# A change to a kernel

A Trainium2 kernel in Tile. Each change is traced through the code before it is run; then its result is given, and at the end why.

## The inputs

From the reference program:

~~~python
D_MODEL = 1024
BATCH = 1
SEQ = 512
DEPTH = 2
N_MIXERS = 2
DN_HEADS = 8
DN_HEAD_DIM = 128
DN_INNER = DN_HEADS * DN_HEAD_DIM
DN_CONV = 4
DN_CHUNK = 64
DN_IN_COLS = 4 * DN_INNER + 2 * DN_HEADS
CV_WIDTH = 31
MEM_LEN = 256
XA_HEADS = 4
XA_HEAD_DIM = D_MODEL // XA_HEADS
D_FF = 4 * D_MODEL
N_DN_LAYERS = (DEPTH + 1) // 2
N_CV_LAYERS = DEPTH // 2
RMS_EPS = 1e-6
LN_EPS = 1e-5
kernel_name = "hybrid_deltanet_conformer_xattn_trunk"
_drawn_inputs = setup_inputs
def setup_inputs(seed: int = 0) -> dict:
    key = jax.random.key(seed)
    ks = jax.random.split(key, 32)
    f32 = jnp.float32
    def nrm(k, shape, scale):
        return jax.random.normal(k, shape, f32) * scale
    def gain(k, shape):
        return 1.0 + 0.02 * jax.random.normal(k, shape, f32)
    dt = jax.random.uniform(ks[6], (N_DN_LAYERS, DN_HEADS), f32, 1e-3, 1e-1)
    return {
        "x": jax.random.normal(ks[0], (BATCH, SEQ, D_MODEL), f32),
        "mem": jax.random.normal(ks[1], (BATCH, MEM_LEN, D_MODEL), f32),
        "dn_norm": gain(ks[2], (N_DN_LAYERS, D_MODEL)),
        "dn_w_in": nrm(ks[3], (N_DN_LAYERS, D_MODEL, DN_IN_COLS), D_MODEL ** -0.5),
        "dn_w_conv": nrm(ks[4], (N_DN_LAYERS, DN_CONV, 3 * DN_INNER), DN_CONV ** -0.5),
        "dn_a_log": jnp.log(jax.random.uniform(ks[5], (N_DN_LAYERS, DN_HEADS), f32, 1.0, 16.0)),
        "dn_dt_bias": dt + jnp.log(-jnp.expm1(-dt)),
        "dn_out_norm": gain(ks[7], (N_DN_LAYERS, DN_HEAD_DIM)),
        "dn_w_out": nrm(ks[8], (N_DN_LAYERS, DN_INNER, D_MODEL), DN_INNER ** -0.5),
        "cv_norm": gain(ks[9], (N_CV_LAYERS, D_MODEL)),
        "cv_w_pw1": nrm(ks[10], (N_CV_LAYERS, D_MODEL, 2 * D_MODEL), D_MODEL ** -0.5),
        "cv_b_pw1": nrm(ks[11], (N_CV_LAYERS, 2 * D_MODEL), 0.02),
        "cv_w_dw": nrm(ks[12], (N_CV_LAYERS, CV_WIDTH, D_MODEL), CV_WIDTH ** -0.5),
        "cv_b_dw": nrm(ks[13], (N_CV_LAYERS, D_MODEL), 0.02),
        "cv_ln_g": gain(ks[14], (N_CV_LAYERS, D_MODEL)),
        "cv_ln_b": nrm(ks[15], (N_CV_LAYERS, D_MODEL), 0.02),
        "cv_w_pw2": nrm(ks[16], (N_CV_LAYERS, D_MODEL, D_MODEL), D_MODEL ** -0.5),
        "cv_b_pw2": nrm(ks[17], (N_CV_LAYERS, D_MODEL), 0.02),
        "xa_norm": gain(ks[18], (DEPTH, D_MODEL)),
        "xa_mem_norm": gain(ks[19], (DEPTH, D_MODEL)),
        "xa_w_q": nrm(ks[20], (DEPTH, D_MODEL, D_MODEL), D_MODEL ** -0.5),
        "xa_w_kv": nrm(ks[21], (DEPTH, D_MODEL, 2 * D_MODEL), D_MODEL ** -0.5),
        "xa_w_o": nrm(ks[22], (DEPTH, D_MODEL, D_MODEL), D_MODEL ** -0.5),
        "mlp_norm": gain(ks[23], (DEPTH, D_MODEL)),
        "mlp_w_up": nrm(ks[24], (DEPTH, D_MODEL, D_FF), D_MODEL ** -0.5),
        "mlp_w_down": nrm(ks[25], (DEPTH, D_FF, D_MODEL), D_FF ** -0.5),
        "final_norm": gain(ks[26], (D_MODEL,)),
    }
def setup_inputs(seed=0):
    import zlib
    import numpy as np
    out = dict(_drawn_inputs(seed))
    spreads = {}
    factors = {'dn_norm': 2.832,
     'dn_out_norm': 4.828,
     'cv_norm': 7.231,
     'cv_b_pw1': 7.209,
     'cv_b_dw': 3.95,
     'cv_ln_g': 6.89,
     'cv_ln_b': 7.95,
     'cv_b_pw2': 4.931,
     'xa_norm': 8.0,
     'xa_mem_norm': 8.0,
     'final_norm': 2.812}
    for name, (base, spread) in spreads.items():
        noise = np.random.default_rng([zlib.crc32(name.encode()), seed]).standard_normal(out[name].shape)
        drawn = base * np.exp(spread * noise) if base else spread * noise
        out[name] = __import__('jax').numpy.asarray(drawn.astype(out[name].dtype))
    for name, factor in factors.items():
        out[name] = (out[name] * factor).astype(out[name].dtype)
    return out
~~~

## The kernel

This version passes the check below. Parts that the changes do not touch are left out, as marked.

~~~python
from contextlib import ExitStack
import concourse.bass as bass
import concourse.tile as tile
from concourse import mybir
from concourse.masks import make_identity
from concourse._compat import with_exitstack
F32 = mybir.dt.float32
F32R = mybir.dt.float32r
AF = mybir.ActivationFunctionType
ALU = mybir.AluOpType
AX = mybir.AxisListType
P = 128
NT = 512
NTAP = 5
KT = 8
EPS = 1e-6
LN_EPS = 1e-5
_VECS = ["dn_norm", "cv_norm", "xa_norm0", "xa_norm1", "xa_mem0", "xa_mem1", "mlp_norm0", "mlp_norm1",
         "ln_g", "ln_b", "b_pw2", "b_dw"]
OFF = {n: 8 * i for i, n in enumerate(_VECS)}
_o = 8 * len(_VECS)
OFF["b_pw1"] = _o
# ... lines 23 to 29 left out
NPRM = _o
NVEC = 8 * len(_VECS)
@with_exitstack
def tile_trunk(ctx, tc, xT, memT, prm_d, adt_d, bdw_d, tap_d, fin_d, w_ab, w_kq, w_v, w_z, w_dno, w_pw1, w_pw2,
               w_q, w_k, w_vv, w_o, w_up, w_dn, yT):
    nc = tc.nc
    pe, act, dve, pool = nc.tensor, nc.scalar, nc.vector, nc.gpsimd
    cp = ctx.enter_context(tc.tile_pool(name="cp", bufs=1))
    wp = ctx.enter_context(tc.tile_pool(name="wp", bufs=2))
    fsp = ctx.enter_context(tc.tile_pool(name="fsp", bufs=3))
    up = ctx.enter_context(tc.tile_pool(name="up", bufs=NSLOT))
    sp = ctx.enter_context(tc.tile_pool(name="sp", bufs=13))
    psp = ctx.enter_context(tc.tile_pool(name="psp", bufs=8, space=bass.MemoryType.PSUM))
    cnt = [0]
    def nm(s):
        cnt[0] += 1
        return f"{s}_{cnt[0]}"
    def slot(dt=F32, s="u", shape=(P, NT)):
        return up.tile(list(shape), dt, tag="u", name=nm(s))
    def psum(s="ps"):
        return psp.tile([P, NT], F32, tag="ps", name=nm(s))
    def small(n, s="sm"):
        return sp.tile([P, n], F32, tag="sm", name=nm(s))
    def const(shape, s, dt=F32):
        return cp.tile(list(shape), dt, tag=s, name=s)
    def tt(e, o, a, b, op):
        return e.tensor_tensor(out=o, in0=a, in1=b, op=op)
    def stt(o, a, s, b, op0, op1):
        return dve.scalar_tensor_tensor(out=o, in0=a, scalar=s, in1=b, op0=op0, op1=op1)
    def ts(e, o, a, s1, op0, s2=None, op1=None):
        if op1 is None:
            e.tensor_scalar(out=o, in0=a, scalar1=s1, scalar2=None, op0=op0)
        else:
            e.tensor_scalar(out=o, in0=a, scalar1=s1, scalar2=s2, op0=op0, op1=op1)
    def c4(t):
        return t.rearrange("p (c i) -> p c i", c=4)
    def over_i(t4, n=P):
        return t4.unsqueeze(2).to_broadcast([P, t4.shape[1], n])
    def over_c(t, n=4):
        return t.unsqueeze(1).to_broadcast([P, n, t.shape[1]])
    prm = const([P, NPRM], "prm")
    def pc(name, i=0):
        return prm[:, OFF[name] + i:OFF[name] + i + 1]
    def load_x(then=None):
        r = []
        for t in range(KT):
            h = slot(s="x")
            nc.sync.dma_start(out=h, in_=xT[t * P:(t + 1) * P, :])
            r.append(h)
            if then and t in then:
                then[t]()
        return r
    nc.sync.dma_start(out=prm[:, 0:NVEC], in_=prm_d[:, 0:NVEC])
    raw0 = wp.tile([P, 1024], F32, tag="raw", name="raw0", bufs=NRAW)
    def piece(e, i):
        e.dma_start(out=raw0[:, i * 256:(i + 1) * 256], in_=w_kq[0][:, i * 256:(i + 1) * 256])
    piece(act, 0)
    wab = slot(s="wab")[:, 0:P]
    xin = load_x({0: lambda: nc.sync.dma_start(out=wab, in_=w_ab), 2: lambda: piece(nc.sync, 2), 4: lambda: piece(nc.sync, 3)})
    adt = const([P, 16], "adt")
    ident = const([P, P], "ident")
    make_identity(nc, ident)
    ones = const([P, P], "ones")
    pool.memset(ones, 1.0)
    warm = psum("warm")
    for i in range(WARM):
        pe.matmul(warm[:, 0:P], ones, ones, start=True, stop=True)
    tri_le = const([P, P], "tri_le")
    pool.affine_select(out=tri_le, in_=ones, pattern=[[1, P]], compare_op=ALU.is_ge, fill=0.0,
                       base=0, channel_multiplier=-1)
    tri_gt = const([P, P], "tri_gt")
    pool.affine_select(out=tri_gt, in_=ones, pattern=[[-1, P]], compare_op=ALU.is_gt, fill=0.0,
                       base=0, channel_multiplier=1)
    ident_r = const([P, P], "ident_r", F32R)
    act.copy(ident_r, ident)
    piece(act, 1)
    later = const([P, P], "later", F32R)
    ts(pool, later, tri_le, 1.0, ALU.subtract, 1e30, ALU.mult)
    tri_mid = const([P, P], "tri_mid")
    ts(pool, tri_mid, tri_le, tri_le[:, 63:64], ALU.subtract)
    ind = const([P, 4], "ind")
    headm = const([P, 8], "headm")
    eps_rms = const([P, 1], "eps_rms")
    pool.memset(eps_rms, EPS)
    eps_ln = const([P, 1], "eps_ln")
    pool.memset(eps_ln, LN_EPS)
    order, srcs = [], {}
    def plan(key, src, n=2):
        srcs[key] = src
        for hf in range(n):
            order.append((key, hf))
    def plan_kv(layer, lo=0, hi=8):
        for i in range(lo, hi):
            if i < 4:
                plan(("K", layer, i), w_k[layer, i])
            else:
                plan(("V", layer, i - 4), w_vv[layer, i - 4])
    def plan_x(layer):
        for h in range(4):
            plan(("xq", layer, h), w_q[layer, h])
        for h in range(4):
            plan(("xo", layer, h), w_o[layer, h])
    def plan_mlp(layer, last=False):
        for kind, g in MLP_ORDER:
            if last and (kind, g) == ("dn", 3):
                break
            for i in range(4):
                plan((kind, layer, g * 4 + i), (w_up if kind == "up" else w_dn)[layer, g * 4 + i])
    for kind, gq in DN_ORDER:
        for i in range(2):
            j = gq * 2 + i
# ... lines 141 to 157 left out
    plan_x(1)
    plan_mlp(1, True)
    ws = {"next": 0, "split": 0, "load": 1, "raw": {0: raw0}, "hl": {}}
    def wload():
        u = ws["load"]
        key, hf = order[u]
        ws["load"] += 1
        raw = wp.tile([P, 1024], F32, tag="raw", name=nm("raw"), bufs=NRAW)
        nc.sync.dma_start(out=raw, in_=srcs[key][:, hf * 1024:(hf + 1) * 1024])
        ws["raw"][u] = raw
    def wsplit():
# ... lines 169 to 173 left out
        h = wp.tile([P, 1024], F32R, tag="wh", name=nm("wh"), bufs=NW)
        lo = wp.tile([P, 1024], F32R, tag="wl", name=nm("wl"), bufs=NW)
        ins = [act.copy(h, raw)]
        if u < 4:
            tc.keep_in_program_order(ins[0])
        (kind, i, *j), hf = order[u]
        gp = kind == "pw1" and 2 * i + hf > 6 or j and kind == "K" and i == 1 and hf == 0
        ins.append(tt(pool if gp else dve, lo, raw, h.bitcast(F32), ALU.subtract))
        if not gp:
            ws["ins"] = ins[1]
# ... lines 184 to 186 left out
    def wnext(key, hf):
        i = ws["next"]
        assert order[i] == (key, hf), (order[i], key, hf)
        while ws["load"] < min(i + NRAW + 2, len(order)):
            wload()
        while ws["split"] < min(i + (NW if i > 1 else 1 + i), len(order)):
            wsplit()
        ws["next"] += 1
        return ws["hl"].pop(i)
    def mm3(ps, wk, xk, first, last):
        (wh, wl), (xh, xl) = wk, xk
        pe.matmul(ps, wh, xh, start=first, stop=False)
        pe.matmul(ps, wh, xl, start=False, stop=False)
        pe.matmul(ps, wl, xh, start=False, stop=last)
    def wk(w, k):
        c = slice(k * P, (k + 1) * P)
        return w[0][:, c], w[1][:, c]
    def proj(w, xs, ps, k0=0, k1=KT):
        for k in range(k0, k1):
            mm3(ps, wk(w, k), xs[k], k == 0, k == KT - 1)
    def halves(key, hf, xs, reg, name, cut=4):
        st = {}
        def first():
            st["w"] = wnext(key, hf)
            reg[name] = psum("h")
            proj(st["w"], xs, reg[name], 0, cut)
        return [first, lambda: proj(st["w"], xs, reg[name], cut, 8)]
    def proj_moving(w, hf, q, xs, pss, cs_=None):
        for c, ps in enumerate(pss):
            if cs_ is not None and c not in cs_:
                continue
            cs = slice(c * P, (c + 1) * P)
            for kk in range(2):
                k = q * 4 + hf * 2 + kk
                xh, xl = xs[k]
                s = slice(kk * 512, (kk + 1) * 512)
                pe.matmul(ps, xh[:, cs], w[0][:, s], start=k == 0, stop=False)
                pe.matmul(ps, xh[:, cs], w[1][:, s], start=False, stop=False)
                pe.matmul(ps, xl[:, cs], w[0][:, s], start=False, stop=k == KT - 1)
    def split(src, s):
        h = slot(F32R, s + "h")
        act.copy(h, src)
        lo = slot(F32R, s + "l")
        tt(dve, lo, src, h.bitcast(F32), ALU.subtract)
        return h, lo
    urgent = []
    def run(mains, sides):
        last = max(int(k[0]) for k in sides) + 1
        for i in range(max(len(mains), last)):
            low = ws.get("ins")
            if i < len(mains):
                mains[i]()
            with ExitStack() as stack:
                if low is not None and i > FENCE:
                    stack.enter_context(tc.issue_after(low.ins))
                for k in sorted(k for k in sides if k[0] == i):
                    for f in sides[k]:
                        urgent.clear()
                        f()
                        if urgent and i > FENCE:
                            stack.enter_context(tc.issue_after(urgent[-1].ins))
    class Sides(dict):
        def at(self, i, rank, f, *a):
            self.setdefault((i, rank), []).append(lambda: f(*a))
    def diag2(v, n):
        vh = sp.tile([P, n], F32R, tag="sm", name=nm("vh"))
        dve.tensor_copy(vh, v)
        vl = small(n, "vl")
        tt(dve, vl, v, vh.bitcast(F32), ALU.subtract)
        r = []
        for x in (vh.bitcast(F32), vl):
            d = slot(F32R, "dg")[:, 0:n * P]
            tt(dve, d.rearrange("p (c i) -> p c i", c=n), over_c(ident, n), over_i(x), ALU.mult)
            r.append(d)
        return r
    def spread2(ps, dg):
        for i in range(2):
            pe.matmul(ps, later, dg[i], start=i == 0, stop=i == 1)
    def root_table():
        tc.keep_in_program_order(act.activation(small(1), eps_ln, AF.Sqrt))
    class Norm:
        def __init__(self, gname, eng=None, two=True):
            self.eng, self.two = eng or pool, two
            self.g, self.acc, self.xs, self.n = gname, None, [], 0
        def add(self, t, h):
            self.parts(t, h)
            self.square(h)
        def parts(self, t, h, pin=lambda i: i):
            xh = slot(F32R, "xh")
            pin(act.activation(xh, h, AF.Copy, scale=pc(self.g, t)))
            xl = slot(F32R, "xl")
            pin(stt(xl, h, pc(self.g, t), xh.bitcast(F32), ALU.mult, ALU.subtract))
            self.xs.append((xh, xl))
        def square(self, h):
            sq = slot(s="sq")
            ins = act.activation(sq, h, AF.Square)
            self.n += 1
            if self.acc is None:
                self.acc = sq
            else:
                tt(dve if self.n == KT else self.eng, self.acc, self.acc, sq, ALU.add)
            return ins
        def stat(self):
            ps = psum("ssq")
            for c in range(4):
                cs = slice(c * P, (c + 1) * P)
                ins = pe.matmul(ps[:, c:c + 1], self.acc[:, cs], ones[:, 0:1], start=True, stop=True)
                if not self.two:
                    tc.keep_in_program_order(ins)
            sd = small(4, "sd")
            act.activation(sd, ps[:, 0:4], AF.Sqrt, bias=eps_rms, scale=1.0 / 1024)
            self.tok = small(4, "rstd")
            dve.reciprocal(self.tok, sd)
            if self.two:
                self.dg = diag2(self.tok, 4)
                return
            self.dg = slot(s="dg")
            tt(dve, c4(self.dg), over_c(ident), over_i(self.tok), ALU.mult)
        def spread(self):
            ps2 = psum("rb")
            if self.two:
                spread2(ps2, self.dg)
            else:
                pe.matmul(ps2, ones, self.dg, start=True, stop=True)
            self.rb = slot(s="rb")
            act.copy(self.rb, ps2)
    def keepc(n, s):
        return cp.tile([P, n], F32, tag=s, name=s)
    def hcv(t, gq, c):
        return t.rearrange("p (h c) -> p h c", c=4)[:, 4 * gq:4 * gq + 4, c]
    class DeltaNet:
        def __init__(self, norm):
            self.n, self.xs = norm, norm.xs
            for n, s in ((64, "abt"), (32, "beta"), (32, "g"), (96, "egd"), (32, "sek"), (32, "nk"),
                         (32, "s_all"), (32, "sdec"), (32, "s_neg"), (32, "sdec_neg"), (32, "ssq"), (4, "tok")):
                setattr(self, s, keepc(n, s))
            self.V = cp.tile([P, P], F32R, tag="gsum", name="gsum")
            self.L = {}
            for s in ("DtM", "KT", "Kt", "Ai", "QT", "BT", "U", "VT", "VB", "Z", "OG", "ps", "M"):
                setattr(self, s, {})
            self.DB, self.fs = {}, {}
            self.S = [None, None]
        def gates(self):
# ... lines 330 to 334 left out
            for c in range(4):
                pe.transpose(ps_t[:, c * 32:(c + 1) * 32], ab[0:32, c * P:(c + 1) * P], ident[0:32, 0:32])
            abt, beta, g = self.abt, self.beta, self.g
            abp = ps_t[:, 0:128].rearrange("p (c x) -> p x c", c=4)
# ... lines 339 to 341 left out
            def hc3(t):
                return t.rearrange("p (h c) -> p h c", c=4)
# ... lines 344 to 347 left out
            y = small(32)
            act.activation(y, nx, AF.Exp)
            e1 = small(32)
            act.activation(e1, abt[:, 0:32], AF.Exp, scale=-1.0)
            ea = small(8)
            act.activation(ea, adt[:, 0:8], AF.Exp)
            den = small(32)
            ts(dve, den, y, 2.0, ALU.add)
            rc = small(32)
            dve.reciprocal(rc, den)
# ... lines 358 to 361 left out
            p = small(32)
            ts(dve, p, s2, 1.0 / 15, ALU.mult)
            for n in (13, 11, 9, 7, 5, 3):
                stt(p, p, 1.0 / n, s2, ALU.add, ALU.mult)
            lg = small(32)
            stt(lg, p, 1.0, s_, ALU.add, ALU.mult)
            mx = small(32)
            ts(dve, mx, xx, 0.0, ALU.max)
            spl = small(32)
            stt(spl, lg, -2.0, mx, ALU.mult, ALU.subtract)
            tt(dve, hc3(g), hc3(spl), over_i(ea, 4), ALU.mult)
            self.grep = slot(s="grep")[:, 0:P]
            dve.tensor_copy(self.grep.rearrange("p (a x) -> p a x", a=4), over_c(g))
            e2 = small(32)
            ts(dve, e2, e1, 1.0, ALU.add)
            dve.reciprocal(beta, e2)
        def decay_const(self, gq):
            if gq == 0:
                tc.keep_in_program_order(dve.tensor_reduce(out=ind, in_=ident.rearrange("p (x c) -> p c x", c=4),
                                                           op=ALU.add, axis=AX.X))
                hx = small(32)
                dve.tensor_reduce(out=hx, in_=ident.rearrange("p (x c) -> p x c", c=4), op=ALU.add, axis=AX.X)
                dve.tensor_reduce(out=headm, in_=hx.rearrange("p (a h) -> p h a", h=8), op=ALU.add, axis=AX.X)
                self.R = slot(F32R, "R")
                pool.tensor_copy(c4(self.R)[64:128], over_i(ind)[64:128])
            self.L[gq] = slot(F32R, "L")
            pool.tensor_copy(c4(self.L[gq])[0:64], over_i(headm[:, 4 * gq:4 * gq + 4])[0:64])
        def decay_sums(self):
            ps = psum("ct")
            pe.matmul(ps[:, 0:P], self.grep, tri_mid, start=True, stop=True)
            v = self.V
            act.copy(v, ps[:, 0:P])
            for a in (1, 3):
                rs = slice(32 * a, 32 * a + 32)
                tt(dve, v[rs], ps[rs, 0:P], v[rs].bitcast(F32), ALU.subtract)
            urgent.append(tt(dve, c4(self.R)[0:64], over_c(v.bitcast(F32))[0:64], over_i(ind)[0:64], ALU.mult))
        def decay_in(self, gq):
            urgent.append(stt(c4(self.L[gq])[64:128], over_c(self.V.bitcast(F32))[64:128], -1.0,
                over_i(headm[:, 4 * gq:4 * gq + 4])[64:128], ALU.mult, ALU.mult))
        def decay(self, hs):
            if 0 in hs:
                ps_g = psum("gsum")
                pe.matmul(ps_g[:, 0:32], ones, self.g, start=True, stop=True)
                pe.matmul(ps_g[:, 32:64], tri_gt, self.g, start=True, stop=True)
                pe.matmul(ps_g[:, 64:96], tri_le, self.g, start=True, stop=True)
                act.activation(self.egd, ps_g[:, 0:96], AF.Exp)
            for h in hs:
                ps = psum("dt")
                pe.matmul(c4(ps), ident_r, over_c(later), start=True, stop=False)
                pe.matmul(ps, self.L[h // 4][:, h % 4 * P:h % 4 * P + P], self.R, start=False, stop=True)
                dt = slot(s="dt")
                act.activation(dt, ps, AF.Exp)
                self.DtM[h] = dt
        def conv_raw(self, ps):
            raw = wp.tile([P, 542], F32, tag="cv", name=nm("cv"), bufs=NCV)
            pool.memset(raw[:, 0:3], 0.0)
            tt(dve, raw[:, 3:515], ps, self.n.rb, ALU.mult)
            return raw
        def conv_taps(self, raw, ti, npool):
            w = [pc("w_conv", ti * 4 + j) for j in range(4)]
            a = slot(s="cva")
            act.activation(a, raw[:, 0:512], AF.Copy, scale=w[0])
            for j in range(1, 4):
                if j <= npool:
                    b = slot(s="cvq")
                    act.activation(b, raw[:, j:j + 512], AF.Copy, scale=w[j])
                    tt(pool, a, a, b, ALU.add)
                else:
                    stt(a, raw[:, j:j + 512], w[j], a, ALU.mult, ALU.add)
            return a
        def silu(self, d, key):
            act.activation(d[key], d[key], AF.Silu)
        def ev_k(self, h):
            self.KT[h] = self.conv_taps(self.conv_raw(self.ps.pop(("k", h))), 8 + h, CONV_K)
        def ev_q(self, h):
            self.M["q", h] = self.conv_taps(self.conv_raw(self.ps.pop(("q", h))), h, CONV_Q)
        def k2(self, h):
            hc = slice(h * 4, h * 4 + 4)
            gq = h // 4
            kT = self.KT[h]
            ps = psum("kt")
            for c in range(4):
                pe.transpose(ps[:, c * P:(c + 1) * P], kT[:, c * P:(c + 1) * P], ident)
            psg = psum("G")
            for c in range(4):
                cs = slice(c * P, (c + 1) * P)
                pe.matmul(psg[:, cs], kT[:, cs], kT[:, cs], start=True, stop=True)
            sqk = slot(s="sqk")
            act.activation(sqk, ps, AF.Square)
            kt = slot(s="kt")
            act.copy(kt, ps)
            self.Kt[h] = kt
            bt0 = self.BT[h] = slot(s="bt")
            tt(dve, bt0, psg, self.DtM[h], ALU.mult)
            ssk = small(4)
            dve.tensor_reduce(out=ssk, in_=c4(sqk), op=ALU.add, axis=AX.X)
            ts(dve, self.sek[:, hc], ssk, EPS, ALU.add)
            rk = small(4)
            dve.reciprocal(rk, self.sek[:, hc])
            tt(dve, self.s_all[:, hc], rk, self.beta[:, hc], ALU.mult)
            tt(pool, c4(bt0), c4(bt0), over_i(self.s_all[:, hc]), ALU.mult)
        def q2(self, h):
            hc = slice(h * 4, h * 4 + 4)
            kT, qT = self.KT[h], self.M.pop(("q", h))
            ps = psum("ai")
            for c in range(4):
                cs = slice(c * P, (c + 1) * P)
                pe.matmul(ps[:, cs], kT[:, cs], qT[:, cs], start=True, stop=True)
            sqq = slot(s="sqq")
            act.activation(sqq, qT, AF.Square)
# ... lines 472 to 476 left out
        def q3(self, h):
            hc = slice(h * 4, h * 4 + 4)
            sqq = self.M.pop(("sqq", h))
            ps = psum("ssq")
            for c in range(4):
                pe.matmul(ps[:, c:c + 1], sqq[:, c * P:(c + 1) * P], ones[:, 0:1], start=True, stop=True)
            ts(dve, self.ssq[:, hc], ps[:, 0:4], EPS, ALU.add, EPS * P, ALU.mult)
        def fs_in(self, h):
            gq, bt, n = h // 4, c4(self.BT[h]), h % 4 * 4
            if gq not in self.DB:
                self.DB[gq] = fsp.tile([P, 1024], F32, tag="fs", name=nm("DB"))
                pool.memset(self.DB[gq], 0.0)
            db = self.DB[gq].rearrange("p (i n) -> p i n", n=32)
            for b in range(4):
                bs = slice(32 * b, 32 * b + 32)
                (dve.tensor_copy if gq else act.copy)(db[bs, :, n:n + 4], bt[bs, :, bs].rearrange("p c i -> p i c"))
        def fs_begin(self, gq):
            X = fsp.tile([P, 1024], F32, tag="fs", name=nm("X"))
            pool.memset(X, 0.0)
            pool.memset(X[:, 0:1024:33], 1.0)
            FT = fsp.tile([P, 1024], F32, tag="fs", name=nm("FT"))
            dve.transpose(out=FT, in_=self.DB.pop(gq))
            self.fs[gq] = FT, X
        def fs_steps(self, gq, j0, j1):
            B3, X3 = [t.rearrange("p (i j) -> p i j", j=32) for t in self.fs[gq]]
            for j in range(j0, min(j1, 31)):
                n, w = 31 - j, j + 1
                tmp = slot(s="fst")
                t3 = tmp[:, 0:n * w].rearrange("p (i j) -> p i j", j=w)
                tt(dve, t3, B3[:, w:32, j:w].to_broadcast([P, n, w]),
                   X3[:, j:w, 0:w].to_broadcast([P, n, w]), ALU.mult)
                tt(dve, X3[:, w:32, 0:w], X3[:, w:32, 0:w], t3, ALU.subtract)
        def fs_end(self, gq):
            t = fsp.tile([P, 1024], F32, tag="fs", name=nm("UB"))
            dve.transpose(out=t, in_=self.fs[gq][-1])
            self.fs[gq] = t.rearrange("p (i n) -> p n i", n=32)
        def mg_pre(self, h):
            u0, bt = slot(s="u0"), self.BT.pop(h)
            pool.memset(u0, 0.0)
            for b in range(4):
                bs = slice(32 * b, 32 * b + 32)
                pool.memset(c4(bt)[bs, :, bs], 0.0)
            self.M[h] = u0, bt
        def mg_a(self, h):
            (u0, bt), n = self.M[h], slice(h % 4 * 4, h % 4 * 4 + 4)
            for b in range(4):
                bs = slice(32 * b, 32 * b + 32)
                (act.copy if b % 2 else dve.tensor_copy)(c4(u0)[bs, :, bs], self.fs[h // 4][bs, n, :])
            x0 = slot(s="x0")
            dve.transpose(out=x0, in_=u0)
            self.M[h] = u0, x0, bt
        def mg_w(self, h):
            u0, x0, bt = self.M[h]
            ps = psum("mg")
            for c in range(4):
                pe.matmul(c4(ps)[:, c, 0:96], bt[:, c * P:(c + 1) * P], c4(x0)[:, c, 0:96], start=True, stop=True)
            w = slot(s="w")
            act.activation(c4(w)[:, :, 0:96], c4(ps)[:, :, 0:96], AF.Copy, scale=-1.0)
            self.M[h] = u0, u0, w, 1
        def mg_y(self, h):
# ... lines 537 to 541 left out
            for c in range(4):
                pe.matmul(c4(ps)[0:r, c, cs], c4(w)[k, c, 0:r], c4(y)[k, c, cs], start=True, stop=True)
            if n < 3:
                y = slot(s="y")
                act.copy(c4(y)[0:r, :, 32 * n + 32:128], c4(ps)[0:r, :, 32 * n + 32:128])
            tt(dve, c4(u0)[0:r, :, cs], c4(u0)[0:r, :, cs], c4(ps)[0:r, :, cs], ALU.add)
            self.M[h] = u0, y, w, n + 1
        def mg_end(self, h):
            self.mg_y(h)
            self.U[h] = self.M.pop(h)[0]
        def ev_v(self, h):
            self.M["v", h] = self.conv_raw(self.ps.pop(("v", h)))
        def tap_v(self, h):
            self.VT[h] = self.conv_taps(self.M.pop(("v", h)), 16 + h, CONV_V[h])
        def norm_k(self, gq):
            hs = slice(16 * gq, 16 * gq + 16)
            act.activation(self.nk[:, hs], self.sek[:, hs], AF.Sqrt)
            tt(dve, self.sdec[:, hs], self.s_all[:, hs], self.egd[:, 32 + 16 * gq:48 + 16 * gq], ALU.mult)
            for a, b in ((self.s_neg, self.s_all), (self.sdec_neg, self.sdec)):
                act.activation(a[:, hs], b[:, hs], AF.Copy, scale=-1.0)
        def v2(self, gq, c):
            ps = psum("vt")
            for i in range(4):
                pe.transpose(ps[:, i * P:(i + 1) * P], self.VT[4 * gq + i][:, c * P:(c + 1) * P], ident)
            vb = slot(s="vb")
            tt(dve, c4(vb), c4(ps), over_i(hcv(self.nk, gq, c)), ALU.mult)
            self.VB[gq, c] = vb
        def mm_z(self, gq, u, half):
            q, hf = u // 2, u % 2
            if u == 0 and half == 0:
                self.ps["z"] = [psum("z") for _ in range(4)]
            if half == 0:
                self.M["wz"] = wnext(("z", gq * 2 + q), hf)
            proj_moving(self.M["wz"], hf, q, self.xs, self.ps["z"], (0, 1) if half == 0 else (2, 3))
        def ev_z(self, gq):
            for c in range(4):
                z = slot(s="z")
                act.activation(z, self.ps["z"][c], AF.Silu, scale=self.tok[:, c:c + 1])
                self.Z[gq, c] = z
        def rec(self, gq, c, step):
# ... lines 582 to 584 left out
            M = self.M
            def egt(h):
                return self.egd[:, 64 + 4 * h + c:65 + 4 * h + c]
            if step == 0:
                r = self.VB[gq, c]
                if c > 0:
                    ps = psum("kS")
                    for i, h, isl in hs:
                        pe.matmul(ps[:, isl], self.KT[h][:, cs], self.S[gq][:, isl], start=True, stop=True)
                    r = slot(s="r")
                    for i, h, isl in hs:
                        urgent.append(stt(r[:, isl], ps[:, isl], egt(h), self.VB[gq, c][:, isl], ALU.mult, ALU.subtract))
                    if c < 3:
                        Se = slot(s="Se")
                        for i, h, isl in hs:
                            act.activation(Se[:, isl], self.S[gq][:, isl], AF.Copy, scale=egl[:, 4 * h + c:4 * h + c + 1])
                        M["Se"] = Se
                M["r"] = r
            elif step == 1:
                ps = psum("vn")
                for i, h, isl in hs:
                    pe.matmul(ps[:, isl], self.U[h][:, cs], M["r"][:, isl], start=True, stop=True)
                if c < 3:
                    M["vnd"] = vnd = slot(s="vnd")
                    urgent.append(tt(dve, c4(vnd), c4(ps), over_i(hcv(self.sdec_neg if c else self.sdec, gq, c)), ALU.mult))
                M["vn"] = vn = slot(s="vn")
                for i, h, isl in hs:
                    act.activation(vn[:, isl], ps[:, isl], AF.Copy,
                                   scale=(self.s_neg if c else self.s_all)[:, 4 * h + c:4 * h + c + 1])
            else:
                S0 = self.S[gq]
                if c < 3:
                    ps = psum("S")
                    for i, h, isl in hs:
                        pe.matmul(ps[:, isl], self.Kt[h][:, cs], M["vnd"][:, isl], start=True, stop=True)
                    S1 = slot(s="S")
                    if c == 0:
                        act.copy(S1, ps)
                    else:
                        urgent.append(tt(dve, S1, M["Se"], ps, ALU.add))
                    self.S[gq] = S1
                o = None
                if c > 0:
                    ps = psum("qS")
                    for i, h, isl in hs:
                        pe.matmul(ps[:, isl], self.QT[h][:, cs], S0[:, isl], start=True, stop=True)
                    o = slot(s="oq")
                    for i, h, isl in hs:
                        act.activation(o[:, isl], ps[:, isl], AF.Copy, scale=egt(h))
                pso = psum("o")
                for i, h, isl in hs:
                    pe.matmul(pso[:, isl], self.Ai[h][:, cs], M["vn"][:, isl], start=True, stop=True)
                M["o", gq, c] = pso, o
        def o_gate(self, gq, c):
# ... lines 639 to 651 left out
        def o_norm(self, gq):
            me = small(16)
            stt(me.rearrange("p (c h) -> p c h", h=4), self.M.pop(("ms", gq)).rearrange("p (c h) -> p c h", h=4), 1.0 / P,
                self.ssq[:, 16 * gq:16 * gq + 16].rearrange("p (h c) -> p c h", c=4), ALU.mult, ALU.add)
            sd = small(16)
            tc.keep_in_program_order(act.activation(sd, me, AF.Sqrt))
            rc = small(16)
            dve.reciprocal(rc, sd)
            for c in range(4):
                og = c4(self.OG[gq, c])
                tt(dve if c == 3 else pool, og, og, over_i(rc[:, 4 * c:4 * c + 4]), ALU.mult)
        def head_out(self, h):
            ps = psum("ogT")
            for c in range(4):
                cs = slice(c * P, (c + 1) * P)
                pe.transpose(ps[:, cs], self.OG[h // 4, c][:, (h % 4) * P:(h % 4 + 1) * P], ident)
            oh = slot(F32R, "oh")
            act.activation(oh, ps, AF.Copy, scale=pc("out_norm"))
            ol = slot(F32R, "ol")
            stt(ol, ps, pc("out_norm"), oh.bitcast(F32), ALU.mult, ALU.subtract)
            return oh, ol
    mem = {}
    def mem_load():
        mem["m"] = []
        for j in range(4):
            m = slot(s="mem")
            nc.sync.dma_start(out=m, in_=memT[j])
            mem["m"].append(m)
    def mem_square(j):
        sq = slot(s="msq")
        act.activation(sq, mem["m"][j], AF.Square)
        if j == 0:
            mem["acc"] = sq
        else:
            tt(pool, mem["acc"], mem["acc"], sq, ALU.add)
    def mem_stat():
        ps = psum("mssq")
        for mt in range(2):
            for i in range(2):
                o = i * 256 + mt * P
                pe.matmul(ps[:, mt:mt + 1], mem["acc"][:, o:o + P], ones[:, 0:1], start=i == 0, stop=i == 1)
        sd = small(2, "msd")
        act.activation(sd, ps[:, 0:2], AF.Sqrt, bias=eps_rms, scale=1.0 / 1024)
        mem["tok"] = keepc(2, "mtok")
        dve.reciprocal(mem["tok"], sd)
        for k in ("m", "acc"):
            del mem[k]
    def mem_diag():
        act.copy(later, ones)
        mem["dg"] = diag2(mem["tok"], 2)
    def mem_spread():
        ps = psum("mrs")
        spread2(ps[:, 0:256], mem.pop("dg"))
        mem["rs"] = slot(s="mrs")
        act.copy(mem["rs"][:, 0:256], ps[:, 0:256])
    def mem_gain(layer, half):
        gn = f"xa_mem{layer}"
        if half == 0:
            mem["xs"] = []
        for j in (2 * half, 2 * half + 1):
            if layer == 1:
                m = mem["m"][j].rearrange("p (k t) -> p k t", k=2)
                tt(dve, m, m, over_c(mem["rs"][:, 0:256], 2), ALU.mult)
            mh = slot(F32R, "mh")
            ml = slot(F32R, "ml")
            for i in range(2):
                ks = slice(i * 256, (i + 1) * 256)
                src = mem["m"][j][:, ks]
                g = pc(gn, 2 * j + i)
                act.activation(mh[:, ks], src, AF.Copy, scale=g)
                stt(ml[:, ks], src, g, mh[:, ks].bitcast(F32), ALU.mult, ALU.subtract)
                mem["xs"].append((mh[:, ks], ml[:, ks]))
    KV = {}
    def kv_unit(layer, u):
        if u == 0:
            KV[layer] = ([], {})
        K, V = KV[layer]
        if u < 8:
            if u % 2 == 0:
                mem["ps"] = psum("K")
            hf = u % 2
            proj(wnext(("K", layer, u // 2), hf), mem["xs"], mem["ps"][:, hf * 256:(hf + 1) * 256])
            if hf == 1 and layer == 1:
                kh, kl = slot(F32R, "Kh"), slot(F32R, "Kl")
                act.copy(kh, mem["ps"])
                tt(dve, kl, mem["ps"], kh.bitcast(F32), ALU.subtract)
                K.append((kh, kl))
            elif hf == 1:
                kf = slot(s="kf")
                mem["kf"] = tt(dve, kf.rearrange("p (k t) -> p k t", k=2), mem["ps"].rearrange("p (k t) -> p k t", k=2),
                               over_c(mem["rs"][:, 0:256], 2), ALU.mult)
                K.append(split(kf, "K"))
        else:
# ... lines 745 to 753 left out
    def v_ev(layer, g):
        V = KV[layer][1]
        for mt in range(2):
            r, ps = mem["tok"][:, mt:mt + 1], mem["ps"][mt]
            vh, vl = slot(F32R, "Vh"), slot(F32R, "Vl")
            if layer == 1:
                act.copy(vh, ps)
                tt(dve, vl, ps, vh.bitcast(F32), ALU.subtract)
            else:
                act.activation(vh, ps, AF.Copy, scale=r)
                stt(vl, ps, r, vh.bitcast(F32), ALU.mult, ALU.subtract)
            V[mt, g] = vh, vl
    def xattn(layer, norm, hres, nxt):
        K, V = KV[layer]
        xs = norm.xs
        st = {}
        def q_mm(m):
            st["ps", m] = psum("q")
            proj(wnext(("xq", layer, m // 2), m % 2), xs, st["ps", m])
        def q_ev(m):
            qf = slot(s="qf")
            stt(qf, st.pop(("ps", m)), 1.0 / 16, norm.rb, ALU.mult, ALU.mult)
            st["q", m] = split(qf, "q")
        def sc(h):
            pr = []
            kh, kl = K[h]
            for tp in range(2):
                ps = psum("sc")
                mxn = small(2)
                for i in range(2):
# ... lines 784 to 786 left out
                    for d in range(2):
                        ks = slice(d * 256, (d + 1) * 256)
                        qh, ql = st["q", 2 * h + d]
                        pe.matmul(o, qh[:, t_], kh[:, ks], start=d == 0, stop=False)
                        pe.matmul(o, qh[:, t_], kl[:, ks], start=False, stop=False)
                        pe.matmul(o, ql[:, t_], kh[:, ks], start=False, stop=d == 1)
                dve.tensor_reduce(out=mxn, in_=ps.rearrange("p (t m) -> p t m", t=2), op=ALU.max,
                                  axis=AX.X, negate=True)
                pe_ = slot(s="pexp")
                sm = small(2)
                for i in range(2):
                    act.activation(pe_[:, i * 256:(i + 1) * 256], ps[:, i * 256:(i + 1) * 256], AF.Exp,
                                   bias=mxn[:, i:i + 1], accum_out=sm[:, i:i + 1])
                rs = small(2)
                dve.reciprocal(rs, sm)
                p3 = pe_.rearrange("p (t m) -> p t m", t=2)
                tt(pool, p3, p3, over_i(rs, 256), ALU.mult)
                pr.append(pe_)
            st["p", h] = pr
        def tr(h):
            pts = []
            for mt in range(2):
                ps = psum("pT")
                for t in range(4):
                    pe.transpose(ps[:, t * P:(t + 1) * P],
                                 st["p", h][t // 2][:, (t % 2) * 256 + mt * P:(t % 2) * 256 + (mt + 1) * P],
                                 ident)
                pts.append(split(ps, "pT"))
            st["pt", h] = pts
        outs = [None] * 8
        def pv(h):
            for d in range(2):
                ps = psum("pv")
                for mt in range(2):
                    vh, vl = V[mt, h // 2]
                    vs = slice((h % 2) * 256 + d * P, (h % 2) * 256 + (d + 1) * P)
                    mm3(ps, (vh[:, vs], vl[:, vs]), st["pt", h][mt], mt == 0, mt == 1)
                outs[2 * h + d] = split(ps, "ao")
        new = []
        def o_ev(m, ps):
            hn = slot(s="h")
            tt(dve, hn, ps, hres[m], ALU.add)
            new.append(hn)
            nxt.add(m, hn)
        def ow(m):
            return wnext(("xo", layer, m // 2), m % 2), psum("xo")
# ... lines 833 to 869 left out
        def up_ev(g, i, ps):
            t = slot(s="rl")
            stt(t, ps, 0.0, norm.rb, ALU.max, ALU.mult)
            u = slot(s="u2")
            act.activation(u, t, AF.Square)
            hid.setdefault(g, []).append(split(u, "u"))
# ... lines 876 to 907 left out
    def phased(t):
        return t.rearrange("p (t s) -> p s t", s=4)
    def by_phase(t):
        return t.rearrange("p (s t) -> p s t", s=4)
    TAPS = {}
    def taps(m):
        TAPS[m] = []
        for i in range(9):
            t = slot(s="tap")
            nc.sync.dma_start(out=t, in_=tap_d[m - NTAP, i])
            TAPS[m].append(t)
    def conformer(norm, hres, nxt):
# ... lines 920 to 922 left out
        Y = [[slot(s="cy") for _ in range(2)] for _ in range(4)]
        for y in Y:
            nc.sync.dma_start(out=y[1], in_=bdw_d[512:1024].partition_broadcast(P))
        def pw_mm(m, hf):
            st[m, hf] = psum("pw")
            proj(wnext(("pw1", m), hf), xs, st[m, hf])
        def pw_ev(m):
# ... lines 930 to 934 left out
            if m == 0:
                x4 = c4(wp.tile([P, 544], F32, tag="cv", name=nm("xp"), bufs=NCV))
# ... lines 937 to 940 left out
            if m < NTAP:
                x7 = fsp.tile([P, 1024], F32, tag="fs", name=nm("x7"))[:, 0:1008].rearrange("p (q t) -> p q t", q=7)
# ... lines 943 to 947 left out
            x = wp.tile([P, 544], F32, tag="cv", name=nm("xg"), bufs=NCV)
# ... lines 949 to 959 left out
        def behind(ins, f, *a):
            if ins is None:
                return f(*a)
            with tc.issue_after(ins.ins):
                return f(*a)
        def pool_conv(m, x4):
            a = acc[m] = slot(s="ca")
            def tap(d):
                w, u, e = pc("w_tap", m * 31 + 30 - d), d // 4, d % 4
                if d == 0:
                    act.activation(c4(a), x4[:, :, 8:136], AF.Identity, scale=w, bias=pc("b_dw", m))
                    return
                b = slot(s="cvp")
                act.activation(c4(b)[:, e:4], x4[:, 0:4 - e, 8 - u:136 - u], AF.Copy, scale=w)
                if e:
                    act.activation(c4(b)[:, 0:e], x4[:, 4 - e:4, 7 - u:135 - u], AF.Copy, scale=w)
                tt(pool, a, a, b, ALU.add)
            return [lambda d=d: tap(d) for d in range(31)]
        def dve_conv(m, x7):
            def tap(d):
                w, u, e = pc("w_tap", m * 31 + 30 - d), d // 4, d % 4
                src = x7[:, 3 - e:7 - e, 8 - u:136 - u]
                if d == 0:
                    st["ca"] = psum("ca")
                    act.activation(c4(st["ca"]), src, AF.Identity, scale=w, bias=pc("b_dw", m))
                    return
                a = c4(st["ca"])
                first["tap"] = dve.scalar_tensor_tensor(out=a, in0=src, scalar=w, in1=a, op0=ALU.mult, op1=ALU.add)
                if d == 30:
                    acc[m] = slot(s="ca")
                    act.copy(acc[m], st.pop("ca"))
# ... lines 991 to 994 left out
            def tap_p(d):
                w, u, e = pc("w_tap", m * 31 + 30 - d), d // 4, d % 4
                y = b if d == n else slot(s="cvp")
                act.activation(c4(y), x7[:, 3 - e:7 - e, 8 - u:136 - u], AF.Copy, scale=w)
                if d > n:
                    tt(pool, b, b, y, ALU.add)
                st["share"] = d
            def join():
                assert st["share"] == 30
                first["tap"] = tt(dve, st["ca"], st["ca"], b, ALU.add)
                acc[m] = slot(s="ca")
                act.copy(acc[m], st.pop("ca"))
            todo_p.extend(lambda d=d: tap_p(d) for d in range(n, 31))
            return [lambda d=d: tap(d) for d in range(n)] + [join]
        def taps_pool(n):
            for _ in range(min(len(todo_p), n)):
                todo_p.pop(0)()
        def taps_dve(n):
            for _ in range(min(len(todo), n)):
                todo.pop(0)()
        turned = set()
        def moments(q):
            assert {2 * q, 2 * q + 1} <= turned
            for r in range(4):
                dve.bn_stats(out=bn[:, (r * 4 + q) * 6:(r * 4 + q) * 6 + 6],
                             in_=Y[r][q // 2][:, q % 2 * 256:q % 2 * 256 + 256])
        def turn(m):
            ps = psum("cvT")
            for r in range(4):
                pe.transpose(ps[:, r * P:(r + 1) * P], acc[m][:, r * P:(r + 1) * P], ident)
            del acc[m]
            for r in range(4):
                y = ps[:, r * P:(r + 1) * P]
                act.copy(Y[r][m // 4][:, m % 4 * P:m % 4 * P + P], y)
            turned.add(m)
# ... lines 1030 to 1077 left out
        after = {}
# ... lines 1079 to 1123 left out
    hl0 = wp.tile([P, 1024], F32R, tag="wh", name="wh0", bufs=NW), wp.tile([P, 1024], F32R, tag="wl", name="wl0", bufs=NW)
# ... lines 1125 to 1127 left out
    for i in range(4):
        s = slice(i * 256, (i + 1) * 256)
        pin(act.copy(hl0[0][:, s], raw0[:, s]))
        pin(tt(dve, hl0[1][:, s], raw0[:, s], hl0[0][:, s].bitcast(F32), ALU.subtract))
        for k in (2 * i, 2 * i + 1):
            n0.parts(k, xin[k], pin)
            if k == 0:
                wab3 = wab.rearrange("p (k x) -> p k x", k=KT)
                pin(act.copy(ab3[:, :, 0:16], wab3))
                pin(tt(dve, ab3[:, :, 16:32], wab3, ab3[:, :, 0:16].bitcast(F32), ALU.subtract))
    pin(n0.square(xin[0]))
    wsplit()
    D = DeltaNet(n0)
    mains, S = [], Sides()
    at = {}
    def main(kind, h):
        at[kind, h] = len(mains)
        mains.extend(halves((kind, h // 2), h % 2, n0.xs, D.ps, (kind, h), 3 if (kind, h) == ("k", 2) else 4))
    def mm_ab():
        w = wnext(("k", 0), 0)
        D.ps["ab"], D.ps["k", 0] = psum("ab"), psum("h")
        for k in range(KT):
            (xh, xl), (wh, wl), ps = n0.xs[k], wk(w, k), D.ps["k", 0]
            pe.matmul(ps, wh, xh, start=k == 0, stop=False)
            pe.matmul(ps, wl, xh, start=False, stop=False)
            pe.matmul(ps, wh, xl, start=False, stop=k == KT - 1)
            pe.matmul(D.ps["ab"][0:32, :], abp[:, 32 * k:32 * k + 32], xh, start=k == 0, stop=False)
            pe.matmul(D.ps["ab"][0:16, :], abp[:, 32 * k:32 * k + 16], xl, start=False, stop=k == KT - 1)
    mains.extend([mm_ab, lambda: None, lambda: None, lambda: None])
    at["k", 0] = 2
# ... lines 1158 to 1170 left out
    def squares(t0, t1):
        for t in range(t0, t1):
            n0.square(xin[t])
# ... lines 1174 to 1197 left out
    for h in range(8):
        S.at(K2[h], 2, D.k2, h)
        S.at(K2[h] + 2, 5, D.fs_in, h)
        S.at(Q2[h], 2, D.q2, h)
        S.at(Q2[h] + 1, 3, D.q3, h)
# ... lines 1203 to 1236 left out
    def do_mm(q, m):
        if m % 2 == 0:
            wdo[0] = wnext(("do", 2 * q + m // 4), m // 2 % 2)
        ps = psum("do")
        for k in range(4):
            mm3(ps, wk(wdo[0], m % 2 * 4 + k), os_[4 * q + k], k == 0, k == 3)
        return ps
    def do_first(m):
        ps = do_mm(0, m)
        tt(dve, xres[m], ps, xres[m], ALU.add)
# ... lines 1247 to 1256 left out
    def do_ev(m, ps):
        hn = slot(s="h")
        tt(dve, hn, ps, xres[m], ALU.add)
        h.append(hn)
        n1.add(m, hn)
# ... lines 1262 to 1273 left out
    LAST = ((0, 0), (1, 0), (0, 1), (1, 1), (2, 0), (2, 1), (3, 0), (3, 1))
    ws_ = []
    def load():
        for m in range(2):
            raw = wp.tile([P, 1024], F32, tag="raw", name=nm("raw"), bufs=NRAW)
            nc.sync.dma_start(out=raw, in_=w_dn[1, 12 + len(ws_) // 4][:, m * 1024:m * 1024 + 1024])
            ws_.extend([split(raw[:, q * 512:(q + 1) * 512], "wd") for q in range(2)])
    def finish(hid, cur):
        gt = fsp.tile([P, 1024], F32, tag="fs", name=nm("gt"))
        nc.sync.dma_start(out=gt, in_=fin_d.partition_broadcast(P))
        st = {}
        for c, g in LAST:
# ... lines 1286 to 1289 left out
            for j in range(4):
                pe.matmul(ps[:, j * P:(j + 1) * P], cur[4 * g + j][:, cs], ident, is_transpose=True, start=j == 0, stop=False)
            for k in range(KT):
                (xh, xl), (h, lo) = hid[k], ws_[8 * g + k]
                pe.matmul(ps, xh[:, cs], h, start=False, stop=False)
                pe.matmul(ps, xl[:, cs], h, start=False, stop=False)
                pe.matmul(ps, xh[:, cs], lo, start=False, stop=k == KT - 1)
            ss = small(1)
            act.activation(slot(s="fq"), ps, AF.Square, accum_out=ss)
            y = slot(s="y")
            if g == 0:
                b = small(1)
                ts(dve, b, ss, 1.0 / 1024, ALU.mult, EPS, ALU.add)
                tt(dve, y, ps, gt[:, gs], ALU.mult)
                st[c] = y, b
                continue
            y0, b = st.pop(c)
            sd, rc = small(1), small(1)
            act.activation(sd, ss, AF.Sqrt, bias=b, scale=1.0 / 1024)
            dve.reciprocal(rc, sd)
            act.activation(y0, y0, AF.Copy, scale=rc)
            stt(y, ps, rc, gt[:, gs], ALU.mult, ALU.mult)
            nc.sync.dma_start(out=yT[cs, 0:512], in_=y0)
            nc.sync.dma_start(out=yT[cs, 512:1024], in_=y)
    mlp(1, n5, h, None, None, finish, load)
NSLOT = 69
NCV = 6
NRAW = 3
PRE = ((2, 4), (2, 6))
DN_ORDER = (("k", 0), ("q", 0), ("z", 0), ("v", 0), ("k", 1), ("q", 1), ("z", 1), ("v", 1))
LAG = (0, 0, 1)
WARM = 9
SQ0 = 8
FENCE = 9
T_STAT = 5
T_DEC = 15
NW = 3
CONV_K, CONV_Q, CONV_V = 0, 1, (1, 1, 0, 0, 1, 1, 0, 0)
DEC1 = (39, 45)
K2 = (16, 15, 18, 19, 45, 46, 49, 48)
Q2 = (18, 20, 22, 23, 48, 50, 50, 53)
FS = ((22, 9), (52, 8))
MG = (36, 68)
V2 = (10, 9)
MGAIN = 12
ONORM = (74, 88)
HO = 77
REC = (44, 75)
MEM = 50
MSQ = 16
TAPV = (37, 38, 39, 40, 69, 69, 70, 71)
MLP_ORDER = [("up", 0), ("up", 1), ("dn", 0), ("up", 2), ("dn", 1), ("up", 3), ("dn", 2), ("dn", 3)]
TAPS_U = (6,) * 16 + (3, 2, 1, 2, 2, 2, 2, 2, 3) + (0,) * 7
TAPS_C = {5: 9, 6: 7, 7: 5}
SHARE = 8
CONV_SEQ = [("p", i) for i in range(16)] + [("k", i) for i in range(16)]
CONV_AFTER = [(3, ("t", 6)), (11, ("d", 1)), (14, ("c", 5, 0, 1, 2, 3)), (14, ("t", 7)), (16, ("c", 6, 0, 1, 2, 3)),
              (16, ("d", 2)), (18, ("c", 7, 0, 1, 2, 3)), (19, ("d", 0)), (23, ("d", 3)), (26, ("s", 0)), (27, ("d", 4)), (27, ("l", 0))]
CONV_AFTER += [(24, ("m", 3)), (25, ("m", 0)), (26, ("m", 1)), (27, ("m", 2))]
CONV_AFTER.sort(key=lambda a: (a[0], "ctdsml".find(a[1][0])))
CONV_AFTER += [(_i, ("o", _m)) for _m, _i in enumerate((29, 29, 30, 30, 30, 31, 31, 31))]
def _tiles_a(np, w):
    k, c = w.shape
    return w.reshape(k // 128, 128, c // 128, 128).transpose(2, 1, 0, 3)
def _pack_a(np, w, order=None):
    t = _tiles_a(np, w)
    if order is not None:
        t = t[order]
    m = t.shape[0]
    return np.ascontiguousarray(t.reshape(m // 2, 2, 128, 1024).transpose(0, 2, 1, 3).reshape(m // 2, 128, 2048))
def _pack_b(np, w):
    c = w.shape[1]
    t = w.reshape(2, 4, 128, c // 512, 512).transpose(3, 0, 2, 1, 4)
    return np.ascontiguousarray(t.reshape(c // 512 * 2, 128, 2048))
# ... lines 1364 to 1382 left out
    def vec(v):
        return v.reshape(-1, 128).T
# ... lines 1385 to 1416 left out
def kernel(**inputs):
# ... lines 1418 to 1420 left out
    arrays = _layout(np, inputs)
    nc = _bacc.Bacc("TRN2", target_bir_lowering=False, num_devices=1)
    args = [nc.dram_tensor(n, a.shape, mybir.dt.from_np(a.dtype), kind="ExternalInput").ap()
            for n, a in arrays.items()]
    args.append(nc.dram_tensor("yT", (512, 1024), F32, kind="ExternalOutput").ap())
# ... lines 1426 to 1431 left out
~~~

## The check

Each version is built for the chip and then run in the instruction-level simulator with its race detector on. The run must end, and the outputs must be finite and agree with the reference within bounds. A version can fail by a data race, a semaphore race, a deadlock, NaN or inf, wrong values, a read of memory that it has not written, or a refusal by the build. The simulator fills memory that was never written with NaN and refuses most reads of bytes that still belong to an earlier tile. Tile gives a tile its slot at its first write; tiles of one tag take their slots in the order in which the code first writes them, while other ready work may be reordered; a deadlock over slots is found when the kernel is built. The race detector takes semaphore waits and drains, with what follows from them, as order. Queue order serves between TensorE's matmuls and transposes, except in the row-tile case below; on another engine it does not order a compute instruction's write after an earlier compute instruction's read, whatever the distance. It also counts as data races, when nothing orders them, two engines on one PSUM bank and 32-partition quadrant, reads included; two matmuls from different row tiles of one tiling mode into one bank and quadrant; and two Pool instructions in which different Q7 cores both read or both write the same 16 partitions, the cores being counted from each operand's start partition. A wait on an engine's compute instruction covers its earlier compute instructions. Most reads of SBUF or PSUM bytes last written under another tensor's name are refused, padding included.

## Change 1, to the kernel above

~~~diff
--- before.py
+++ after.py
@@ -100,11 +100,9 @@
     tri_gt = const([P, P], "tri_gt")
     pool.affine_select(out=tri_gt, in_=ones, pattern=[[-1, P]], compare_op=ALU.is_gt, fill=0.0,
                        base=0, channel_multiplier=1)
-    ident_r = const([P, P], "ident_r", F32R)
-    act.copy(ident_r, ident)
     piece(act, 1)
-    later = const([P, P], "later", F32R)
-    ts(pool, later, tri_le, 1.0, ALU.subtract, 1e30, ALU.mult)
+    ones_r = const([P, P], "ones_r", F32R)
+    pool.tensor_copy(ones_r, ones)
     tri_mid = const([P, P], "tri_mid")
     ts(pool, tri_mid, tri_le, tri_le[:, 63:64], ALU.subtract)
     ind = const([P, 4], "ind")
@@ -261,7 +259,7 @@
         return r
     def spread2(ps, dg):
         for i in range(2):
-            pe.matmul(ps, later, dg[i], start=i == 0, stop=i == 1)
+            pe.matmul(ps, ones_r, dg[i], start=i == 0, stop=i == 1)
     def root_table():
         tc.keep_in_program_order(act.activation(small(1), eps_ln, AF.Sqrt))
     class Norm:
@@ -407,10 +405,12 @@
                 act.activation(self.egd, ps_g[:, 0:96], AF.Exp)
             for h in hs:
                 ps = psum("dt")
-                pe.matmul(c4(ps), ident_r, over_c(later), start=True, stop=False)
-                pe.matmul(ps, self.L[h // 4][:, h % 4 * P:h % 4 * P + P], self.R, start=False, stop=True)
+                pe.matmul(ps, self.L[h // 4][:, h % 4 * P:h % 4 * P + P], self.R, start=True, stop=True)
                 dt = slot(s="dt")
-                act.activation(dt, ps, AF.Exp)
+                act.activation(dt, ps, AF.Relu, scale=-1.0)
+                act.activation(dt, dt, AF.Exp, scale=-1.0)
+                pool.affine_select(out=c4(dt), in_=c4(dt), pattern=[[0, 4], [1, P]], compare_op=ALU.is_ge, fill=0.0,
+                                   base=0, channel_multiplier=-1)
                 self.DtM[h] = dt
         def conv_raw(self, ps):
             raw = wp.tile([P, 542], F32, tag="cv", name=nm("cv"), bufs=NCV)
@@ -697,7 +697,6 @@
         for k in ("m", "acc"):
             del mem[k]
     def mem_diag():
-        act.copy(later, ones)
         mem["dg"] = diag2(mem["tok"], 2)
     def mem_spread():
         ps = psum("mrs")
@@ -1326,7 +1325,7 @@
 NW = 3
 CONV_K, CONV_Q, CONV_V = 0, 1, (1, 1, 0, 0, 1, 1, 0, 0)
 DEC1 = (39, 45)
-K2 = (16, 15, 18, 19, 45, 46, 49, 48)
+K2 = (17, 16, 18, 19, 45, 46, 49, 48)
 Q2 = (18, 20, 22, 23, 48, 50, 50, 53)
 FS = ((22, 9), (52, 8))
 MG = (36, 68)
~~~

### Trace

1. The hunks in order.
 - Constants: `ident_r` and `later` (both `[P, P]` F32R, pool `cp`) go. `ones_r` (`[P, P]` F32R, `cp`) arrives, written by `pool.tensor_copy(ones_r, ones)`.
 - `spread2`: the stationary operand becomes `ones_r`.
 - `decay`: the mask matmul goes and the remaining one gets `start=True`. One Exp becomes a Relu and an Exp in place on `dt`, followed by a Pool `affine_select` in place on `dt` (tag `u`).
 - `mem_diag`: the copy `act.copy(later, ones)` goes.
 - `K2`: heads 0 and 1 move from steps 16 and 15 to 17 and 16.

2. Who writes `ones_r` before its first read? `pool.memset(ones, 1.0)` stands above `pool.tensor_copy(ones_r, ones)`, and both cover 128 partitions by 128 columns. The readers are the two matmuls of `spread2`, traced much later through `n.spread` or `mem_spread`. Tile records write-then-read by tile, so PE waits on Pool. Source and destination start at partition 0, so each Q7 core reads the 16 partitions it wrote. The value 1.0 is exact in F32R, and the moving operand `d` from `diag2` is F32R too, so the types match. Space in `cp` falls by 512 bytes per partition.

3. Does `spread2` still compute the same thing? Previously `later` held the mask until `mem_diag` overwrote it with ones. With `ones_r`, output column (c, i) sums over p of the diagonal matrix, giving the token's value in every partition. `mem_spread` passes `ps[:, 0:256]` with `dg` of n=2, that is 2*128 = 256 columns, and the full norm passes 512. Both widths fit one bank. The high part starts with `start=True` and the low part accumulates. The loss of the copy in `mem_diag` removes only an overwrite of a tile no longer present.

4. Are the removed names read elsewhere? The printed code has no remaining `ident_r` or `later`. Parts of `mlp`, `xattn`, `conformer` and others are left out, so an unseen use cannot be ruled out and is not assumed.

5. The PSUM group in `decay`. Now `pe.matmul(ps, self.L[h // 4][:, h % 4 * P:...], self.R, start=True, stop=True)` alone writes all 512 columns on 128 partitions. The Trainium skill's PSUM page says a first matmul clears the bits of the bank and overwrites, so no stale sum survives. For h=0 the slice is `L[0][:, 0:128]`, for h=3 `L[0][:, 384:512]`, and for h=7 `L[1][:, 384:512]`. All rows of `L` and `R` are written: the Pool copies fill `R[64:128]` and `L[0:64]`, while the DVE writes in `decay_sums` and `decay_in` fill the other halves.

6. What number does that matmul give? Rows 0 to 63 contribute the cumulative sum at i, selected by `headm` and `ind`. Rows 64 to 127 contribute minus the sum at p. So ps[p, (c, i)] = G_i - G_p for that head and chunk. The reference point of `tri_mid` cancels. `spl` is minus a softplus and `ea` is positive, so g is negative and G falls with i. For i >= p the exponent is at most 0, apart from rounding.

7. Does the Relu pair preserve it? Relu with scale -1 gives max(-x, 0), then Exp with scale -1 gives exp(-max(-x, 0)) = exp(min(x, 0)). For x = -3 that is exp(-3). For x = 0 on the diagonal it is 1. For a masked element with x = +500 it is exp(0) = 1, so no infinity is created before the mask. A small positive rounding error on a valid element is clamped to 1, which is closer to the true value.

8. Does the select keep the right triangle? With `pattern=[[0, 4], [1, P]]`, base 0 and multiplier -1, the tested value is i - p, independent of c. At p=0 every i from 0 to 127 is kept. At p=64, i=63 gives -1 and is filled with 0, while i=64 gives 0 and is kept. At p=127 only i=127 is kept. That is the support of `tri_le`, which used the same compare and multiplier. The old mask added -1e30 exactly where `tri_le` is 0, so the zeros match. `c4(dt)` is `[P, 4, 128]`, the pattern has counts 4 and 128, and the same view serves for input and output.

9. Legality by engine. The Relu reads PSUM on ScalarE and writes SBUF, which is allowed. The Pool select touches `dt` in SBUF only, so the ban on GpSimd in PSUM is not met. The skill's activation page lists relu as filler in every table set, so the Relu cannot miss its table whatever set is active.

10. Ordering on `dt`. The chain is ACT Relu, ACT Exp in place, Pool select in place, then DVE `tt(dve, bt0, psg, self.DtM[h], ALU.mult)`. `self.DtM[h] = dt` names the same tile throughout, so each link is a tracked dependency, including the ACT link after itself. The PSUM bank is released after the Relu, its only reader. ACT and any other engine do not meet in that bank.

11. Could Pool cores collide when slots are reused? The select starts at partition 0 over 128 partitions, so core k owns 16k to 16k+15. The Pool copy into `R[64:128]` starts at 64 and maps cores differently. If `dt` later inherits the slot of `R`, PE matmuls have read `R` after that copy, and the new tile's first write, the Relu, waits for those reads. The Pool select follows that Relu. In the other direction, a tile that inherits `dt`'s slot waits for its DVE read in `k2`, which waited for the select. `mg_pre` memsets parts of `bt`, whose own first write was DVE `bt0`, ordered by its read of `dt`, which waited for the select. For a reused slot, closed both ways.

12. The `K2` move. `k2(1)` is now at 16 and `k2(0)` at 17. `decay` is placed by lines left out, with `T_DEC = 15`; moving consumers later cannot put them ahead of it. `fs_in` runs at 19, 18, 20, 21 for heads 0 to 3, all before `FS[0]` = 22. The first to run is head 1, and `if gq not in self.DB` makes the buffer for whichever comes first. For head 1, `n` is 4 and for head 0 it is 0, so the columns stay distinct.

13. Do `q2` and the slots stand the delay? `q2(0)` is at 18, after `k2(0)` at 17, and `q2(1)` at 20 after 16. `k2` makes `sqk`, `kt` and `bt` and two small tiles one step later. `KT` is needed by `q2` and `rec` anyway. The part of `q2` that handles `DtM` is left out, but its step did not move. So `k2` begins its long-lived `kt` and `bt` later and extends no printed tile past its old end. `decay` still makes one `u` tile per head, since the Exp and the select work in place. A new wait over the 69 slots or the 13 small ones has no source here; the two transient PSUM tiles of `k2` are read within `k2`.

14. Weighing. Nothing printed fails. The riskiest new access is the in-place `pool.affine_select` on `dt`, closed by `self.DtM[h] = dt`, the tracked tile that `tt(dve, bt0, psg, self.DtM[h], ALU.mult)` waits on. Its arithmetic matches the old mask by step 8. The residual doubt lies in unprinted uses of the removed names and in slot order in left-out lines. The forecast is that the version passes.

Verdict before the run: it passes the check (chance of passing: 87 in 100).

### Result

The version passed the check. It also gave the right result on a Trainium2 chip.

## Why change 1 passed

A near version produced NaN or inf:

~~~text
NonfiniteError: dt.float32@dt_117_608_set:[[512, 128], [1, 512]]_acted has 25325 nonfinite elements, 38.64288330078125%
~~~

From that version to this one:

~~~diff
--- before.py
+++ after.py
@@ -408,5 +408,6 @@
                 pe.matmul(ps, self.L[h // 4][:, h % 4 * P:h % 4 * P + P], self.R, start=True, stop=True)
                 dt = slot(s="dt")
-                act.activation(dt, ps, AF.Exp)
+                act.activation(dt, ps, AF.Relu, scale=-1.0)
+                act.activation(dt, dt, AF.Exp, scale=-1.0)
                 pool.affine_select(out=c4(dt), in_=c4(dt), pattern=[[0, 4], [1, P]], compare_op=ALU.is_ge, fill=0.0,
                                    base=0, channel_multiplier=-1)
@@ -1325,5 +1326,5 @@
 CONV_K, CONV_Q, CONV_V = 0, 1, (1, 1, 0, 0, 1, 1, 0, 0)
 DEC1 = (39, 45)
-K2 = (16, 15, 18, 19, 45, 46, 49, 48)
+K2 = (17, 16, 18, 19, 45, 46, 49, 48)
 Q2 = (18, 20, 22, 23, 48, 50, 50, 53)
 FS = ((22, 9), (52, 8))
~~~

`decay` is where this could most easily break. The matmul leaves ps[p, (c, i)] = G_i - G_p, and the old mask matmul that added -1e30 where i < p is gone. G falls with i because `spl` is negative and `ea` positive, so the exponents in the masked triangle are positive.

`act.activation(dt, ps, AF.Relu, scale=-1.0)` followed by `act.activation(dt, dt, AF.Exp, scale=-1.0)` gives exp(min(x, 0)). That is at most 1 everywhere and, apart from a small positive rounding error clamped to 1, unchanged on the valid triangle. Only then does `pool.affine_select` write the zeros.

The near version ran `act.activation(dt, ps, AF.Exp)` on the raw difference. Its message names a `dt` tile of 128 by 512 elements, with 25325 of 65536 nonfinite. The masked triangle holds 4 * 8128 = 32512 elements, so the count fits overflow inside it; the positions are likely, not printed. The later select would have replaced those values, but the check also refuses inf on the way.

The deciding rule, that an activation may produce nothing nonfinite even briefly, comes from the check's listing of NaN or inf and the message. The sign of the exponent comes from the code. The old kernel was protected by the -1e30 added in PSUM before Exp.

The trace in hindsight. The forecast was right. Step 7 decided it: it worked out exp(min(x, 0)) and saw that a masked element of +500 becomes 1 before the mask. Step 6 supplied the sign that makes this matter, and step 8 showed that the select keeps i >= p. The pass settles for the check step 4's doubt about unseen uses of `ident_r` and `later`, and step 13's doubt about slots. Steps 12 and 13 leaned on left-out lines for where `decay` is scheduled and how `q2` uses `DtM`. The near diff also moves `K2`, and no run separates that move from the clamp, but the message names `dt` after an activation.

To carry over. When an additive mask before Exp is replaced by a select after it, work out the sign and size of the exponent in the discarded region and check that a clamp bounds it before Exp, since the check refuses inf from an activation even in values later overwritten.
